# A change to a kernel

A Trainium2 kernel in raw Bass for eight cores. Each change is traced through the code before it is run; then its result is given, and at the end why.

## The inputs

From the reference program:

~~~python
D_MODEL = 2048
BATCH = 1
SEQ = 512
DEPTH = 1
N_MEM = 256
HEAD_DIM = 128
GDN_HEADS = 8
SB_HEADS = 4
MEM_HEADS = 4
GDN_WIDTH = GDN_HEADS * HEAD_DIM
SB_WIDTH = SB_HEADS * HEAD_DIM
MEM_WIDTH = MEM_HEADS * HEAD_DIM
MIX_WIDTH = GDN_WIDTH + SB_WIDTH + MEM_WIDTH
IN_COLS = 4 * GDN_WIDTH + 2 * GDN_HEADS + 3 * SB_WIDTH + MEM_WIDTH
CONV_WIDTH = 4
GDN_CHUNK = 64
SB_BLOCK = 128
PEER_HEADS = 8
PEER_N_KEYS = 128
PEER_N_EXPERTS = PEER_N_KEYS * PEER_N_KEYS
PEER_TOPK = 16
PEER_D_HALF = 128
PEER_D_QUERY = 2 * PEER_D_HALF
PEER_TOKEN_BLOCK = 128
DEEPNORM_ALPHA = (2 * DEPTH) ** 0.25
DEEPNORM_BETA = (8 * DEPTH) ** -0.25
LN_EPS = 1e-5
RMS_EPS = 1e-6
kernel_name = 'hybrid_gdn_stickbreak_mem_peer_deepnorm'
_drawn_inputs = setup_inputs
def setup_inputs(seed: int = 0) -> dict:
    key = jax.random.key(seed)
    ks = jax.random.split(key, 32)
    f32 = jnp.float32
    L = DEPTH
    def nrm(k, shape, scale):
        return jax.random.normal(k, shape, f32) * scale
    def gain(k, shape):
        return 1.0 + 0.02 * jax.random.normal(k, shape, f32)
    def bias(k, shape):
        return 0.02 * jax.random.normal(k, shape, f32)
    dt = jnp.exp(jax.random.uniform(ks[6], (L, GDN_HEADS), f32, math.log(1e-3), math.log(1e-1)))
    return {
        'x': nrm(ks[0], (BATCH, SEQ, D_MODEL), 1.0),
        'mem': nrm(ks[1], (BATCH, N_MEM, D_MODEL), 1.0),
        'ln_emb_w': gain(ks[2], (D_MODEL,)),
        'ln_emb_b': bias(ks[3], (D_MODEL,)),
        'w_in': nrm(ks[4], (L, D_MODEL, IN_COLS), D_MODEL ** -0.5),
        'conv_w': nrm(ks[5], (L, CONV_WIDTH, 3 * GDN_WIDTH), CONV_WIDTH ** -0.5),
        'a_log': jnp.log(jax.random.uniform(ks[7], (L, GDN_HEADS), f32, 1.0, 16.0)),
        'dt_bias': dt + jnp.log(-jnp.expm1(-dt)),
        'gdn_norm_w': gain(ks[8], (L, HEAD_DIM)),
        'sb_norm_w': gain(ks[9], (L, SB_WIDTH)),
        'mem_norm_w': gain(ks[10], (L, MEM_WIDTH)),
        'ln_mem_w': gain(ks[11], (L, D_MODEL)),
        'ln_mem_b': bias(ks[12], (L, D_MODEL)),
        'w_mem_kv': nrm(ks[13], (L, D_MODEL, 2 * MEM_WIDTH), D_MODEL ** -0.5),
        'w_out': nrm(ks[14], (L, MIX_WIDTH, D_MODEL), MIX_WIDTH ** -0.5 * DEEPNORM_BETA),
        'ln1_w': gain(ks[15], (L, D_MODEL)),
        'ln1_b': bias(ks[16], (L, D_MODEL)),
        'peer_wq': nrm(ks[17], (L, D_MODEL, PEER_HEADS * PEER_D_QUERY), D_MODEL ** -0.5),
        'peer_keys1': nrm(ks[18], (L, PEER_N_KEYS, PEER_D_HALF), PEER_D_HALF ** -0.5),
        'peer_keys2': nrm(ks[19], (L, PEER_N_KEYS, PEER_D_HALF), PEER_D_HALF ** -0.5),
        'peer_u': nrm(ks[20], (L, PEER_N_EXPERTS, D_MODEL), D_MODEL ** -0.5),
        'peer_v': nrm(ks[21], (L, PEER_N_EXPERTS, D_MODEL), DEEPNORM_BETA),
        'ln2_w': gain(ks[22], (L, D_MODEL)),
        'ln2_b': bias(ks[23], (L, D_MODEL)),
    }
def setup_inputs(seed=0):
    import zlib
    import numpy as np
    out = dict(_drawn_inputs(seed))
    spreads = {}
    factors = {'gdn_norm_w': 3.017,
     'sb_norm_w': 3.048,
     'mem_norm_w': 2.969,
     'ln2_w': 2.826,
     'ln2_b': 2.879}
    for name, (base, spread) in spreads.items():
        noise = np.random.default_rng([zlib.crc32(name.encode()), seed]).standard_normal(out[name].shape)
        drawn = base * np.exp(spread * noise) if base else spread * noise
        out[name] = __import__('jax').numpy.asarray(drawn.astype(out[name].dtype))
    for name, factor in factors.items():
        out[name] = (out[name] * factor).astype(out[name].dtype)
    return out
~~~

## The kernel

This version passes the check below. Parts that the changes do not touch are left out, as marked.

~~~python
from contextlib import ExitStack, contextmanager
import numpy as np
import concourse.bass as bass
from concourse import mybir
F32 = mybir.dt.float32
F32R = mybir.dt.float32r
U32 = mybir.dt.uint32
ALU = mybir.AluOpType
ACT = mybir.ActivationFunctionType
AX_X = mybir.AxisListType.X
CORES = 8
P = 128
# ... lines 13 to 18 left out
KD = D // P
M = 256
MB = M // P
GH, SH, MH = 8, 4, 4
# ... lines 23 to 31 left out
STEPS = PH * PICKS
# ... lines 33 to 75 left out
EARLY_X, EDGED = KD - 2, 12
# ... lines 77 to 116 left out
class Core:
    def __init__(self, nc, ctx, dram):
# ... lines 119 to 126 left out
        self.ident = sb("ident", [P, P])
# ... lines 128 to 131 left out
        self.both = sb("both", [P, P])
# ... lines 133 to 136 left out
        self.bank = ctx.enter_context(nc.psum_tensor("bank", [P, 8, 512], F32))
# ... lines 138 to 160 left out
    def x_bank(self, k):
        return self.bank[:, (k + 1) % 4, :]
    def x_high(self, act, k, s_y, s_hi):
        scale, bias = self.ln_columns[:, W_EMB, k:k + 1], self.ln_columns[:, B_EMB, k:k + 1]
        act.activation(self.turned[:, k % 4, :], self.x_bank(k), ACT.Identity, scale=scale, bias=bias).then_inc(s_y, 1)
        act.activation(self.act_hi[:, k, :], self.x_bank(k), ACT.Identity, scale=scale, bias=bias).then_inc(s_hi, 1)
# ... lines 167 to 195 left out
        before, n = EARLIER[c][-1:], SLOT[c]
# ... lines 197 to 244 left out
            w = (w_lo if term == 2 else w_hi)[:, k * P:(k + 1) * P]
            x = (lo if term == 1 else hi)[:, k, :]
            mm = pe.matmul(out, w, x, start=(m == 0), stop=(m == SPLIT_MM - 1))
            if m == SPLIT_MM - 1:
                mm.then_inc(self.s_split_used, 1)
    def project_memory(self, pe, accs, c, hi, lo, part=(0, KQ)):
        w_hi, w_lo = self.parts(c)
        first, last = c < len(accs) // MB, c >= UNITS_MEM - len(accs) // MB
        for i in range(*part):
            k, cols = KQ * (c // 2) + i, slice(i * COLS, (i + 1) * COLS)
            if i == 0:
                self.wait_split(pe, c)
            for n in range(MB):
                tokens = slice(n * P, (n + 1) * P)
                for term, (x, w) in enumerate(((hi, w_hi), (lo, w_hi), (hi, w_lo))):
                    mm = pe.matmul(accs[MB * (c % 2) + n], x[:, k, tokens], w[:, cols], start=(first and i == 0 and term == 0),
                                   stop=(last and i == KQ - 1 and term == 2))
        if part[1] == KQ:
            mm.then_inc(self.s_split_used, 1)
    def project_plain(self, pe, out, c, x, part=(0, PLAIN_MM)):
        for k in range(*part):
            if k == 0:
                self.wait_loaded(pe, c)
            mm = pe.matmul(out, self.slot(c)[:, k * P:(k + 1) * P], x[:, k, :], start=(k == 0), stop=(k == PLAIN_MM - 1))
            if k == PLAIN_MM - 1:
                mm.then_inc(self.s_plain_used, 1)
def constants(core, pool, filled, cut):
    for tile in (core.ident, core.both):
        pool.memset(tile[:, :], 0.0).then_inc(filled, 1)
    for tile in (core.ones, core.tri_le, core.tri_ge):
        pool.memset(tile[:, :], 1.0).then_inc(filled, 1)
    pool.memset(core.half_neg[:, :], -0.5).then_inc(filled, 1)
    pool.wait_ge(filled, 6)
    pool.affine_select(out=core.ident[:, :], in_=core.ident[:, :], compare_op=ALU.not_equal, fill=1.0,
                       base=0, pattern=[[-1, P]], channel_multiplier=1).then_inc(cut, 1)
    pool.affine_select(out=core.tri_le[:, :], in_=core.tri_le[:, :], compare_op=ALU.is_ge, fill=0.0,
                       base=0, pattern=[[1, P]], channel_multiplier=-1).then_inc(cut, 1)
    pool.affine_select(out=core.tri_ge[:, :], in_=core.tri_ge[:, :], compare_op=ALU.is_ge, fill=0.0,
                       base=0, pattern=[[-1, P]], channel_multiplier=1).then_inc(cut, 1)
    for n, shift in enumerate((-OWN, 0, OWN)):
        if n:
            pool.wait_ge(cut, 3 + n)
        pool.affine_select(out=core.both[:, :], in_=core.both[:, :], compare_op=ALU.not_equal, fill=1.0,
                           base=shift, pattern=[[-1, P]], channel_multiplier=1).then_inc(cut, 1)
class LayerNorm:
    def __init__(self, core, ctx, name, slots):
        nc = core.nc
        f = lambda n, shape: ctx.enter_context(nc.sbuf_tensor(name + n, [P, slots] + shape, F32))
        self.core, self.slots = core, slots
        self.stats, self.mean_var = ctx.enter_context(nc.sbuf_tensor(name + "_stats", [P, DB, 6], F32)), f("_mean_var", [2])
        columns = f("_columns", [2])
        self.var, self.rstd = (columns[:, :, i:i + 1] for i in range(2))
        self.s_var, self.s_rstd, self.s_scaled = (
            phase_semaphore(nc, ctx, name + n) for n in ("_var_ready", "_rstd_ready", "_rows_scaled"))
    def statistics(self, dve, chain, n, x):
        for q in range(DB):
            chain.mark(dve.bn_stats(self.stats[:, q, :], x[:, q * COLS:(q + 1) * COLS]))
        chain.wait()
    def variance(self, dve, chain, n, rows=P):
        m = n % self.slots
        chain.link(dve.bn_aggr(self.mean_var[0:rows, m, :], self.stats[0:rows, :, :]))
        dve.tensor_scalar(self.var[0:rows, m, :], self.mean_var[0:rows, m, 1:2], LN_EPS, None, ALU.add).then_inc(self.s_var, 1)
    def power(self, pool, n, rows=P):
        m = n % self.slots
        pool.wait_ge(self.s_var, n + 1)
        pool.tensor_tensor(self.rstd[0:rows, m, :], self.var[0:rows, m, :], self.core.half_neg[0:rows, 0:1], ALU.pow).then_inc(self.s_rstd, 1)
    def normalize(self, dve, n, x, signal):
        m = n % self.slots
        dve.wait_ge(self.s_rstd, n + 1)
        dve.tensor_scalar(x, x, self.mean_var[:, m, 0:1], self.rstd[:, m, :], ALU.subtract, ALU.mult).then_inc(signal, 1)
    def center(self, dve, out, x, weight, rows=P):
        dve.scalar_tensor_tensor(out=out, in0=x, scalar=self.mean_var[0:rows, 0, 0:1], in1=weight,
                                 op0=ALU.subtract, op1=ALU.mult).then_inc(self.s_scaled, 1)
    def finish(self, dve, n, x, bias, signal, rows=P):
        dve.wait_ge(self.s_scaled, n + 1)
        dve.scalar_tensor_tensor(out=x, in0=x, scalar=self.rstd[0:rows, 0, :], in1=bias,
                                 op0=ALU.mult, op1=ALU.add).then_inc(signal, 1)
def embed(core):
    nc, dram = core.nc, core.dram
    tiles = [("mem", b) for b in range(MB)] + [("x", b) for b in range(TB)]
# ... lines 325 to 330 stand in the diff
        def sem(name):
            return phase_semaphore(nc, ctx, "embed_" + name)
        mem_hi, mem_lo = sb("mem_hi", [P, KD, M], F32R), sb("mem_lo", [P, KD, M], F32R)
        params = core.ln_columns
        rows = [core.act_lo_raw[:, 0, :], core.act_lo_raw[:, 1, :], core.h1[:, :], core.act_lo_raw[:, 3, :], core.act_hi_raw[:, 3, :], core.raw[:, 5, :]]
        ln = LayerNorm(core, ctx, "ln_in", len(tiles))
        s_filled, s_cut = sem("const_filled"), sem("const_cut")
        s_params, s_real, s_chain = sem("params_loaded"), sem("real_loaded"), sem("dve_chain")
        s_row, s_normed = [sem(f"rows_loaded{r}") for r in range(len(rows))], sem("rows_normed")
        s_mem_turned, s_mem_y, s_mem_hi, s_mem_lo = (sem("mem_" + n) for n in ("turned", "weighed", "high", "low"))
        s_turned, s_y, s_x_hi, s_x_lo = (sem("x_" + n) for n in ("turned", "weighed", "high", "low"))
        s_own, s_edges = sem("own_copied"), sem("edges_cleared")
        block = ctx.enter_context(nc.Block())
        def row(n):
            return rows[n]
        def mem_bank(u):
            return core.bank[:, u % BANKS, :].rearrange("p (k n) -> p k n", k=2)
        def x_bank(k):
            return core.x_bank(k)
        accs = core.memory_accs()
        def mem_y(k):
            return core.turned[:, k % RING, 0:M]
        def weight(kind, k):
            return params[:, kind, k:k + 1]
        @block.sync
        def _(sp):
            def load_rows(n):
                kind, b = tiles[n]
                sp.dma_start(row(n), dram[kind][b * P:(b + 1) * P, :]).then_inc(s_row[n], 16)
            load_rows(0)
            load_rows(1)
            sp.dma_start(params[:, :, :], dram["ln_columns"].rearrange("p (i k) -> p i k", i=4)).then_inc(s_params, 16)
            core.load_unit(sp, 0)
            load_rows(2)
            core.load_unit(sp, 1)
            load_rows(3)
            core.load_unit(sp, 2)
            load_rows(4)
            load_rows(5)
            sp.dma_start(core.real[:, :], dram["real_rows"]).then_inc(s_real, 16)
            sp.dma_start(core.real_edge[:, :, :].rearrange("p n t -> p (n t)"), dram["real_edges"].partition_broadcast(P)).then_inc(s_real, 16)
            for c in (3, 4, 5, FIRST, ATT0 + SQ_UNIT[1], 6, 7, ATT0 + SQ_UNIT[0]):
                core.load_unit(sp, c)
            sp.wait_ge(s_turned, KD)
            for c in range(FIRST + 1, ATT0 + RAW):
                core.load_unit(sp, c)
        @block.gpsimd
        def _(pool):
            constants(core, pool, s_filled, s_cut)
            for n in range(len(tiles)):
                ln.power(pool, n)
        @block.tensor
        def _(pe):
            def turn_mem(u):
                if u >= BANKS:
                    pe.wait_ge(s_mem_hi, 2 * (u - BANKS + 1))
                for i in range(2):
                    for n in range(MB):
                        k = 2 * u + i
                        mm = pe.transpose(mem_bank(u)[:, i, n * P:(n + 1) * P], row(n)[:, k * P:(k + 1) * P], core.ident[:, :])
                mm.then_inc(s_mem_turned, 1)
            def turn(k):
                if k >= BANKS:
                    pe.wait_ge(s_x_hi, k - BANKS + 1)
                for b in range(TB):
                    mm = pe.transpose(x_bank(k)[:, b * P:(b + 1) * P], row(MB + b)[:, k * P:(k + 1) * P], core.ident[:, :])
                mm.then_inc(s_turned, 1)
            def project(c, part=(0, KQ)):
                if part[0] == 0 and c % 2 == 0:
                    pe.wait_ge(s_mem_lo, KQ * (c // 2 + 1))
                core.project_memory(pe, accs, c, mem_hi, mem_lo, part)
            pe.wait_ge(s_cut, 6)
            pe.wait_ge(s_normed, MB)
            for u in range(MEM_PAIRS // 2):
                turn_mem(u)
            project(0)
            for u in range(MEM_PAIRS // 2, MEM_PAIRS):
                turn_mem(u)
            for c in range(1, 5):
                project(c)
            pe.wait_ge(s_mem_hi, KD)
            pe.wait_ge(s_normed, len(tiles))
            for k in range(4):
                turn(k)
            project(5)
            for k in range(4, 8):
                turn(k)
            project(6, (0, KQ - 1))
            for k in range(8, 12):
                turn(k)
            project(6, (KQ - 1, KQ))
            project(7, (0, KQ // 2))
# ... lines 423 to 428 stand in the diff
                act.wait_ge(s_mem_turned, k // 2 + 1)
                if k >= RING:
                    act.wait_ge(s_mem_lo, k - RING + 1)
                src = mem_bank(k // 2)[:, k % 2, :]
                act.activation(mem_y(k), src, ACT.Identity, scale=weight(W_MEM, k), bias=weight(B_MEM, k)).then_inc(s_mem_y, 1)
                act.activation(mem_hi[:, k, :], src, ACT.Identity, scale=weight(W_MEM, k), bias=weight(B_MEM, k)).then_inc(s_mem_hi, 1)
            def x_parts(k):
                act.wait_ge(s_turned, k + 1)
                if k < RING:
                    act.wait_ge(s_mem_lo, KD)
                else:
                    act.wait_ge(s_x_lo, k - RING + 1)
                    act.wait_ge(s_own, k - RING + 1)
                core.x_high(act, k, s_y, s_x_hi)
            act.wait_ge(s_params, 16)
            core.split_hi(act, 0)
            for k in range(4):
                mem_parts(k)
            core.split_hi(act, 1)
            for k in range(4, 12):
                mem_parts(k)
            core.split_hi(act, 2)
            core.split_hi(act, 3)
            for k in range(12, KD):
                mem_parts(k)
            for c in range(4, 7):
                core.split_hi(act, c)
            for k in range(4):
                x_parts(k)
            core.split_hi(act, 7)
            for k in range(4, 12):
                x_parts(k)
            core.split_hi(act, FIRST)
            for k in range(12, EARLY_X):
                x_parts(k)
        @block.vector
        def _(dve):
            chain = Chain(dve, s_chain)
            def statistics(n):
                dve.wait_ge(s_row[n], 16)
                ln.statistics(dve, chain, n, row(n))
                ln.variance(dve, chain, n)
            def normalize(n):
                ln.normalize(dve, n, row(n), s_normed)
            def mem_low(some):
                for k in some:
                    dve.wait_ge(s_mem_hi, k + 1)
                    dve.tensor_tensor(mem_lo[:, k, :], mem_y(k), mem_hi[:, k, :].bitcast(F32), ALU.subtract).then_inc(s_mem_lo, 1)
            def x_low(some):
                for k in some:
                    dve.wait_ge(s_x_hi, k + 1)
                    core.x_low(dve, k, s_x_lo, s_own)
            statistics(0)
            statistics(1)
            normalize(0)
            normalize(1)
            core.split_lo(dve, 0)
            mem_low(range(0, 4))
            statistics(2)
            mem_low(range(4, 8))
            core.split_lo(dve, 1)
            normalize(2)
            statistics(3)
            core.split_lo(dve, 2)
            normalize(3)
            mem_low(range(8, 12))
            core.split_lo(dve, 3)
            statistics(4)
            mem_low(range(12, 14))
            normalize(4)
            core.split_lo(dve, 4)
            statistics(5)
            mem_low(range(14, KD))
            normalize(5)
            core.split_lo(dve, 5)
            core.split_lo(dve, 6)
            x_low(range(0, 4))
            core.split_lo(dve, 7)
            x_low(range(4, 12))
            core.split_lo(dve, FIRST)
            dve.wait_ge(s_real, 32)
            dve.wait_ge(s_x_lo, EDGED)
            dve.wait_ge(s_own, EDGED)
            core.clear_edges(dve, 0, EDGED, s_edges)
            x_low(range(EDGED, EARLY_X))
def attention(core):
    nc, dram = core.nc, core.dram
    bank = core.bank
    with phase(nc) as ctx:
        def sb(name, shape, dt=F32):
            return ctx.enter_context(nc.sbuf_tensor(name, shape, dt))
        def sem(name):
            return phase_semaphore(nc, ctx, "attention_" + name)
        PAIRS = SH // 2
        MEM, STICK = 0, 1
        sq, mq, sv = sb("sq", [P, 2, OWN]), sb("mq", [P, 2, OWN]), sb("sv", [P, T])
        svt, zt = sb("svt", [P, 2, TB, P]), sb("zt", [P, T])
        z, absz, soft = (sb(n, [P, TB, 2, OWN]) for n in ("z", "absz", "soft"))
        neg_max, row_sum, inv_sum = (sb(n, [OWN, 2]) for n in ("neg_max", "row_sum", "inv_sum"))
        prob, prob_t = sb("prob", [OWN, 2, M]), sb("prob_t", [P, 2, MB, OWN])
        o = sb("att_o", [OWN, 2, 2, P])
        o_sq = prob[:, :, :].rearrange("p h (k n) -> p h k n", k=2)
        ms, rstd = (sb(n, [OWN, 4]) for n in ("att_ms", "att_rstd"))
        before, not_before = sb("before", [P, OWN]), sb("not_before", [P, OWN])
        norm_w = sb("att_norm_w", [P, MH + SH])
        wg, wg_parts = sb("wg", [P, KD, 2 * GH]), sb("wg_parts", [P, KD, 2, 2 * GH], F32R)
        s_g_in, s_g_split = sem("gates_in"), sem("gates_split")
        s_params, s_const = sem("params_loaded"), sem("masks_made")
        s_sq, s_mq, s_sv = (sem(f"{n}_copied") for n in ("sq", "mq", "sv"))
        s_spread, s_spread_hi, s_zt = sem("queries_spread"), sem("spread_high"), sem("zt_copied")
        s_z, s_z_sb, s_abs, s_exp, s_ln, s_soft, s_masked = (
            sem(n) for n in ("z_turned", "z_copied", "abs_z", "exp_abs", "ln_one_plus", "softplus", "softplus_masked"))
        s_after, s_arg, s_arg_masked, s_att = (sem(n) for n in ("suffix_sums", "log_weight", "log_weight_masked", "weights"))
        s_scores, s_max, s_exps, s_inv, s_prob = (sem(n) for n in ("mem_scores", "mem_max", "mem_exps", "mem_inverse", "mem_probs"))
        s_svt, s_svt_sb, s_probt, s_probt_sb = (sem(n) for n in ("sv_turned", "svt_copied", "probs_turned", "prob_t_copied"))
        s_own_rows, s_kept = sem("own_turned"), sem("own_kept")
        s_x_y, s_x_hi, s_x_lo, s_x_own, s_edges = (sem("x_" + n) for n in ("weighed", "high", "low", "own_copied", "edges_cleared"))
        s_k_rows, s_k_turned, s_k_copied, s_v_copied = (sem("mem_" + n) for n in ("k_rows_copied", "k_turned", "k_copied", "v_copied"))
        s_o, s_o_sb, s_o_sq, s_ms, s_rstd, s_on, s_turned, s_ot = (
            sem(n) for n in ("o_ready", "o_copied", "square_sums", "mean_squares", "o_rstd", "o_normed", "o_turned", "o_weighed"))
        block = ctx.enter_context(nc.Block())
        def unit(kind, s):
            return ATT0 + kind[s]
        def spread_unit(p):
            return unit(KT_UNIT, 2 * p + 1)
        own = core.act_own[:, :, PAD:PAD + OWN]
        SQ_PS, MQ_PS = (bank[:, 0, i * P:(i + 1) * P].rearrange("p (h n) -> p h n", h=2) for i in range(2))
        OT_PS = bank[:, 0, 2 * P:4 * P].rearrange("p (h k n) -> p h k n", h=2, k=2)
        SPREAD_PS = [bank[:, 1, :], bank[:, 2, :]]
        Z_PS, AFTER_PS = (bank[:, b, :].rearrange("p (b h n) -> p b h n", b=TB, h=2) for b in (1, 2))
        SV_PS, ZT_PS = [bank[:, b, :] for b in (2, 3, 3, 4)], bank[:, 4, :]
        SVT_PS = bank[:, 5, :]
        SCORE_PS = bank[0:OWN, 6, :].rearrange("p (h t) -> p h t", h=2)
        PROBT_PS = bank[:, 6, 0:2 * MB * OWN].rearrange("p (h b n) -> p h b n", h=2, b=MB)
        O_PS = bank[0:OWN, 7, :].rearrange("p (h k n) -> p h k n", h=2, k=2)
        OWN_PS = [bank[0:OWN, b, :] for b in (6, 7, 4, 5)]
        accs = core.memory_accs()
        def k_bank(pair):
            return bank[:, 4 + pair, :].rearrange("p (h t) -> p h t", h=2)
        def flat(tile):
            return tile.rearrange("p b h n -> p (b h n)")
        def piece(tile, r):
            return tile[:, r * PIECE:(r + 1) * PIECE]
        def over_heads(mask):
            return mask.unsqueeze(1).to_broadcast([P, 2, OWN])
        k_rows = core.mk[:, :, :].rearrange("p h t -> p (h t)").rearrange("p (n d) -> p n d", n=MB)
        FIRST_PART, SECOND_PART = 3, 27
        @block.sync
        def _(sp):
            sp.dma_start(norm_w[:, :], dram["att_norm_w"]).then_inc(s_params, 16)
            sp.dma_start(wg[:, :, :], dram["w_gates"]).then_inc(s_g_in, 16)
            for c in range(ATT0 + RAW, GDN0 + RAW):
                core.load_unit(sp, c)
            sp.wait_ge(s_params, 16)
        @block.tensor
        def _(pe):
            def stick_queries(p):
                if p:
                    pe.wait_ge(s_sq, p)
                for h in range(2):
                    core.project_plain(pe, SQ_PS[:, h, :], unit(SQ_UNIT, 2 * p + h), own)
            def memory_query(p, h):
                if h == 0 and p:
                    pe.wait_ge(s_mq, p)
                core.project_plain(pe, MQ_PS[:, h, :], unit(MQ_UNIT, 2 * p + h), own)
            def spread(p, r):
                if r == 0:
                    pe.wait_ge(s_sq, p + 1)
                    for h in range(2):
                        core.wait_loaded(pe, unit(KT_UNIT, 2 * p + h))
                    if p:
                        pe.wait_ge(s_z_sb, p)
                        pe.wait_ge(s_soft, p)
                elif r == 1 and p:
                    pe.wait_ge(s_arg, p)
                elif r == 1:
                    pe.wait_ge(s_sv, 1)
                elif r >= 2:
                    pe.wait_ge(core.s_lo, PIECES * ORDER[spread_unit(p)] + r - 1)
                out = SPREAD_PS[r % 2].rearrange("p (k h n) -> p k h n", k=KD // PIECES, h=2)
                for i in range(KD // PIECES):
                    k = KD // PIECES * r + i
                    for h in range(2):
                        mm = pe.matmul(out[:, i, h, :], core.slot(unit(KT_UNIT, 2 * p + h))[:, k * P:(k + 1) * P], sq[:, h, :], start=True, stop=True)
                        if h == 0 and k == KD - 1:
                            mm.then_inc(core.s_plain_used, 1)
                mm.then_inc(s_spread, 1)
            def meet_x(p, part):
                core.project_split(pe, ZT_PS, spread_unit(p), core.act_hi, core.act_lo, part)
            def values(s, part=(0, SPLIT_MM)):
                if part[0] == 0:
                    if s == 2:
                        pe.wait_ge(s_sv, s)
                    elif s == 3:
                        pe.wait_ge(s_zt, PAIRS)
                core.project_split(pe, SV_PS[s], unit(SV_UNIT, s), core.act_hi, core.act_lo, part)
            def turn_z(p):
                pe.wait_ge(s_zt, p + 1)
                for j in range(TB):
                    mm = pe.transpose(Z_PS[:, j, :, :].rearrange("p h n -> p (h n)"), zt[:, j * P:(j + 1) * P], core.ident[:, :])
                mm.then_inc(s_z, 1)
            def suffix_sums(p):
                pe.wait_ge(s_masked, p + 1)
                for j in range(TB):
                    for jj in range(j, TB):
                        mm = pe.matmul(AFTER_PS[:, j, :, :].rearrange("p h n -> p (h n)"), (core.tri_ge if jj == j else core.ones)[:, :],
                                       soft[:, jj, :, :].rearrange("p h n -> p (h n)"), start=(jj == j), stop=(jj == TB - 1))
                mm.then_inc(s_after, 1)
            def scores(p):
                pe.wait_ge(s_mq, p + 1)
                if p:
                    pe.wait_ge(s_probt_sb, p)
                for h in range(2):
                    mm = pe.matmul(SCORE_PS[:, h, :], mq[:, h, :], core.mk[:, 2 * p + h, :], start=True, stop=True)
                mm.then_inc(s_scores, 1)
            def turn_values(s):
                pe.wait_ge(s_sv, s + 1)
                if s:
                    pe.wait_ge(s_svt_sb, s)
                for j in range(TB):
                    mm = pe.transpose(SVT_PS[:, j * P:(j + 1) * P], sv[:, j * P:(j + 1) * P], core.ident[:, :])
                mm.then_inc(s_svt, 1)
            def turn_probs(p):
                pe.wait_ge(s_prob, p + 1)
                for h in range(2):
                    for j in range(MB):
                        mm = pe.transpose(PROBT_PS[:, h, j, :], prob[:, h, j * P:(j + 1) * P], core.ident[0:OWN, 0:OWN])
                mm.then_inc(s_probt, 1)
            def outputs(p):
                pe.wait_ge(s_probt_sb, p + 1)
                if p:
                    pe.wait_ge(s_ot, 8 * p)
                pe.wait_ge(s_att, p + 1)
                pe.wait_ge(s_svt_sb, 2 * p + 2)
                for h in range(2):
                    s = 2 * p + h
                    for j in range(MB):
                        pe.matmul(O_PS[:, h, MEM, :], prob_t[:, h, j, :], core.mv[:, j, s * P:(s + 1) * P], start=(j == 0), stop=(j == MB - 1))
                    for j in range(TB):
                        mm = pe.matmul(O_PS[:, h, STICK, :], z[:, j, h, :], svt[:, h, j, :], start=(j == 0), stop=(j == TB - 1))
                mm.then_inc(s_o, 1)
            def gates(some):
                for k in some:
                    for term, x in enumerate((core.act_hi, core.act_lo)):
                        pe.matmul(bank[0:4 * GH, GATES_BANK, :], wg_parts[:, k, :, :].rearrange("p a n -> p (a n)"), x[:, k, :],
                                  start=(k == 0 and term == 0), stop=(k == KD - 1 and term == 1))
            def turn_memory_keys():
                pe.wait_ge(s_k_rows, MB)
                for pair in range(MH // 2):
                    for i in range(2):
                        for n in range(MB):
                            mm = pe.transpose(k_bank(pair)[:, i, n * P:(n + 1) * P], k_rows[:, n, (2 * pair + i) * P:(2 * pair + i + 1) * P], core.ident[:, :])
                mm.then_inc(s_k_turned, 1)
            def turn_own():
                pe.wait_ge(s_v_copied, MB)
                for q in range(DB):
                    if q == 2:
                        pe.wait_ge(s_k_copied, MH // 2)
                    for j in range(4):
                        mm = pe.transpose(OWN_PS[q][:, j * P:(j + 1) * P], core.act_own[:, 4 * q + j, PAD:PAD + OWN], core.ident[:, :])
                    mm.then_inc(s_own_rows, 1)
            def turn_outputs(p):
                pe.wait_ge(s_on, p + 1)
                for h in range(2):
                    for kind in (MEM, STICK):
                        mm = pe.transpose(OT_PS[:, h, kind, :], o[:, h, kind, :], core.ident[0:OWN, 0:OWN])
                mm.then_inc(s_turned, 1)
            values(0, (0, 3 * EDGED))
            pe.wait_ge(s_edges, 3)
            stick_queries(0)
            values(0, (3 * EDGED, SPLIT_MM))
            turn_memory_keys()
            turn_own()
            for p in range(PAIRS):
                if p:
                    stick_queries(p)
                    turn_probs(p - 1)
                    turn_values(2 * p - 1)
                for r in range(PIECES):
                    spread(p, r)
                memory_query(p, 0)
                memory_query(p, 1)
                if p:
                    outputs(p - 1)
                else:
                    pe.wait_ge(s_kept, DB)
                meet_x(p, (0, SPLIT_MM // 2))
                scores(p)
                if p:
                    turn_outputs(p - 1)
                else:
                    turn_values(0)
                meet_x(p, (SPLIT_MM // 2, SPLIT_MM))
                values(p + 1, (0, FIRST_PART))
                turn_z(p)
                values(p + 1, (FIRST_PART, SECOND_PART))
                suffix_sums(p)
                values(p + 1, (SECOND_PART, SPLIT_MM))
            values(SH - 1, (0, FIRST_PART))
            turn_values(SH - 2)
            turn_probs(PAIRS - 1)
# ... lines 730 to 742 stand in the diff
            def copied(c, dst, src, signal, scale=1.0):
                core.wait_used(act, c)
                act.activation(dst, src, ACT.Copy, scale=scale).then_inc(signal, 1)
            def spread_high(p, r):
                n = ORDER[spread_unit(p)]
                if r == 0:
                    act.wait_ge(core.s_split_used, n - 1)
                act.wait_ge(s_spread, PIECES * p + r + 1)
                ins = act.activation(piece(core.parts(spread_unit(p))[0], r), SPREAD_PS[r % 2], ACT.Copy)
                ins.then_inc(s_spread_hi if r < PIECES - 1 else core.s_hi, 1)
            def take_values(s):
                if s:
                    act.wait_ge(s_svt, s)
                copied(unit(SV_UNIT, s), sv[:, :], SV_PS[s], s_sv)
            def take_turned_values(s):
                act.wait_ge(s_svt, s + 1)
                if s >= 2:
                    act.wait_ge(s_o, s // 2)
                for j in range(TB):
                    ins = act.activation(svt[:, s % 2, j, :], blocks(SVT_PS)[:, j, :], ACT.Copy, scale=core.real[:, j:j + 1])
                ins.then_inc(s_svt_sb, 1)
            def take_turned_probs(p):
                act.wait_ge(s_probt, p + 1)
                if p:
                    act.wait_ge(s_o, p)
                act.activation(prob_t[:, :, :, :], PROBT_PS, ACT.Copy).then_inc(s_probt_sb, 1)
            for k in range(EARLY_X, KD):
                core.x_high(act, k, s_x_y, s_x_hi)
            for n in range(MB):
                act.activation(k_rows[:, n, :], accs[n], ACT.Copy).then_inc(s_k_rows, 1)
            for n in range(MB):
                act.activation(core.mv[:, n, :], accs[MB + n], ACT.Copy).then_inc(s_v_copied, 1)
            act.wait_ge(s_g_in, 16)
            act.activation(wg_parts[:, :, 0, :], wg[:, :, :], ACT.Copy).then_inc(s_g_split, 1)
            for p in range(PAIRS):
                if p:
                    take_values(2 * p - 1)
                copied(unit(SQ_UNIT, 2 * p + 1), sq[:, :, :], SQ_PS, s_sq, SCALE)
                if p:
                    take_turned_probs(p - 1)
                    take_turned_values(2 * p - 1)
                else:
                    take_values(0)
                    act.wait_ge(s_k_turned, 1)
                    for pair in range(MH // 2):
                        act.activation(core.mk[:, 2 * pair:2 * pair + 2, :], k_bank(pair), ACT.Copy).then_inc(s_k_copied, 1)
                for r in range(PIECES):
                    spread_high(p, r)
                copied(unit(MQ_UNIT, 2 * p + 1), mq[:, :, :], MQ_PS, s_mq, SCALE)
                core.split_hi(act, unit(SV_UNIT, p + 1))
                if p == 0:
                    take_turned_values(0)
                if p:
                    act.wait_ge(s_z, p)
                copied(spread_unit(p), zt[:, :], ZT_PS, s_zt)
                act.wait_ge(s_z, p + 1)
                if p:
                    act.wait_ge(s_o, p)
                act.activation(flat(z[:, :, :, :]), flat(Z_PS), ACT.Copy).then_inc(s_z_sb, 1)
                act.wait_ge(s_abs, p + 1)
                act.activation(flat(absz[:, :, :, :]), flat(absz[:, :, :, :]), ACT.Exp, scale=-1.0).then_inc(s_exp, 1)
                act.wait_ge(s_exp, p + 1)
                act.activation(flat(absz[:, :, :, :]), flat(absz[:, :, :, :]), ACT.Ln, bias=1.0).then_inc(s_ln, 1)
                if p:
                    core.split_hi(act, unit(SV_UNIT, SH - 1))
                act.wait_ge(s_max, p + 1)
                for h in range(2):
                    act.activation(prob[:, h, :], SCORE_PS[:, h, :], ACT.Exp, bias=neg_max[:, h:h + 1], accum_out=row_sum[:, h:h + 1]).then_inc(s_exps, 1)
                act.wait_ge(s_arg_masked, p + 1)
                act.activation(flat(z[:, :, :, :]), flat(z[:, :, :, :]), ACT.Exp).then_inc(s_att, 1)
            take_values(SH - 2)
            core.split_hi(act, GDN0 + U_K)
            take_turned_values(SH - 2)
            take_turned_probs(PAIRS - 1)
            take_values(SH - 1)
            core.split_hi(act, GDN0 + U_V)
            take_turned_values(SH - 1)
        @block.vector
        def _(dve):
            def spread_low(p, r):
# ... lines 823 to 847 left out
            def weigh(p):
                dve.wait_ge(s_turned, p + 1)
                for h in range(2):
                    s = 2 * p + h
                    for kind, head in ((MEM, GH + SH + s), (STICK, GH + s)):
                        hi, lo = core.o_parts[:, head, 0, :], core.o_parts[:, head, 1, :]
                        w = norm_w[:, 2 * s + kind:2 * s + kind + 1]
                        dve.tensor_scalar(hi, OT_PS[:, h, kind, :], w, None, ALU.mult).then_inc(s_ot, 1)
                        dve.wait_ge(s_ot, 8 * p + 4 * h + 2 * kind + 1)
                        dve.scalar_tensor_tensor(out=lo, in0=OT_PS[:, h, kind, :], scalar=w, in1=hi.bitcast(F32), op0=ALU.mult,
                                                 op1=ALU.subtract).then_inc(s_ot, 1)
            for k in range(EARLY_X, KD):
                dve.wait_ge(s_x_hi, k - EARLY_X + 1)
# ... lines 861 to 864 left out
            core.clear_edges(dve, EDGED, KD, s_edges)
# ... lines 866 to 871 left out
            for p in range(PAIRS):
# ... lines 873 to 893 left out
            norm(PAIRS - 1)
            scale_outputs(PAIRS - 1)
            weigh(PAIRS - 1)
        @block.gpsimd
        def _(pool):
# ... lines 899 to 901 left out
            pool.tensor_tensor(before[:, :], core.tri_le[:, P - OWN:P], core.ident[:, P - OWN:P], ALU.subtract).then_inc(s_const, 1)
# ... lines 903 to 905 left out
            for p in range(PAIRS):
# ... lines 907 to 918 left out
            power(PAIRS - 1)
def delta_net(core):
    nc, dram = core.nc, core.dram
    bank = core.bank
    Q, K, V, Z = U_Q, U_K, U_V, U_Z
    with phase(nc) as ctx:
# ... lines 925 to 969 left out
        s_o_mm, s_o, s_o_sq, s_ms, s_rstd, s_on, s_o_turned, s_ot = (
# ... lines 971 to 997 left out
        QK_PS, O_PS, OT_PS = bank[:, 4, 0:OWN], bank[0:OWN, 4, P:2 * P], bank[:, 4, 2 * P:2 * P + OWN]
# ... lines 999 to 1018 left out
        def _(pe):
            def turn_keys(h):
# ... lines 1021 to 1023 left out
                for n in range(TB):
                    mm = pe.transpose(chunk(bank[:, 6, :], n), chunk(y_k, n), core.ident[:, :])
# ... lines 1026 to 1047 left out
            def mix(n):
# ... lines 1049 to 1061 left out
                if EARLY_HEADS[i] == GH - 2 and d == 0:
                    pe.wait_ge(s_ot, GH - 1)
# ... lines 1064 to 1083 left out
            def turn_outputs(h):
                pe.wait_ge(s_on, h + 1)
                pe.transpose(OT_PS, o[:, :], core.ident[0:OWN, 0:OWN]).then_inc(s_o_turned, 1)
            def turn(h):
# ... lines 1088 to 1094 left out
                for n in range(TB):
                    mm = pe.transpose(chunk(bank[:, 7, :], n), chunk(y_v, n), core.ident[:, :])
# ... lines 1097 to 1101 left out
                for lv in range(LEVELS):
                    if lv:
# ... lines 1104 to 1111 left out
                        if lv == 1 and h:
                            turn_outputs(h - 1)
# ... lines 1114 to 1153 left out
            for b in range(TB):
                for part in range(2):
                    mm = pe.matmul(bank[:, 5, b * 2 * GH:(b + 1) * 2 * GH], ab_t[:, b * P:(b + 1) * P],
                                   core.ident[0:4 * GH, part * 2 * GH:(part + 1) * 2 * GH], start=(part == 0), stop=(part == 1))
# ... lines 1158 to 1162 left out
            pe.transpose(bank[0:TB * GH, 2, P:2 * P], gbeta[:, :, :].rearrange("p b h -> p (b h)"), core.ident[:, :]).then_inc(s_g_sums, 1)
# ... lines 1164 to 1173 left out
            for d in range(DB):
                if d == DB // 2:
                    turn_outputs(GH - 1)
# ... lines 1177 to 1274 left out
        def _(dve):
# ... lines 1276 to 1326 left out
            def apply_gate(h):
                dve.wait_ge(s_o_turned, h + 1)
                if h == GH - 1:
                    dve.scalar_tensor_tensor(out=core.o_last[:, :, :], in0=twice(OT_PS), scalar=norm_w[:, 0:1], in1=twice(y_z[:, :]),
                                             op0=ALU.mult, op1=ALU.mult).then_inc(s_ot, 1)
                else:
                    hi, lo = core.o_parts[:, h, 0, :], core.o_parts[:, h, 1, :]
                    chain.link(dve.scalar_tensor_tensor(out=y_z[:, :], in0=OT_PS, scalar=norm_w[:, 0:1], in1=y_z[:, :],
                                                        op0=ALU.mult, op1=ALU.mult))
                    chain.link(dve.tensor_copy(hi, y_z[:, :]))
                    dve.tensor_tensor(lo, y_z[:, :], hi.bitcast(F32), ALU.subtract).then_inc(s_ot, 1)
# ... lines 1338 to 1343 left out
            def turn(h):
# ... lines 1345 to 1352 left out
                for lv in range(LEVELS):
                    if lv == 0:
                        dve.wait_ge(s_low, h + 1)
                        chain.link(dve.tensor_tensor(blocks(inv_t[:, :]), blocks(low_t[:, :]), over_blocks(level_mask[:, 0, :]), ALU.mult))
                        dve.tensor_tensor(blocks(inv_t[:, :]), blocks(inv_t[:, :]), over_blocks(core.ident[:, :]), ALU.add).then_inc(s_xt, 1)
# ... lines 1358 to 1395 left out
                    if lv == 1:
# ... lines 1397 to 1399 left out
                        if h:
                            dve.wait_ge(s_ot, h)
# ... lines 1402 to 1560 left out
def mix_out(core, h1_t, keys, s_keys):
    nc, dram, h1 = core.nc, core.dram, core.h1
    bank = core.bank
    with phase(nc) as ctx:
# ... lines 1565 to 1574 left out
        WARM = 12
# ... lines 1576 to 1583 left out
        def _(pe):
# ... lines 1585 to 1589 left out
            for i in range(WARM):
                pe.matmul(bank[:, 4 + LAST, 0:P], core.ident[:, :], core.ident[:, :], start=True, stop=True)
            for d in range(DB):
                pe.wait_ge(s_normed, d + 1)
                for j in range(QUARTER_KD):
                    k = QUARTER_KD * d + j
                    mm = pe.transpose(bank[:, 4 + d, j * P:(j + 1) * P], h1[:, k * P:(k + 1) * P], core.ident[:, :])
# ... lines 1597 to 1629 left out
def experts(core, h1_t, keys, s_keys):
    nc, dram, h1 = core.nc, core.dram, core.h1
    bank = core.bank
# ... lines 1633 to 1635 left out
    with phase(nc) as ctx:
# ... lines 1637 to 1648 left out
        expert, gates = sb("expert", [P, STEPS], U32), sb("gates", [P, STEPS])
# ... lines 1650 to 1769 left out
        def _(dve):
# ... lines 1771 to 1788 left out
            def route(h):
# ... lines 1790 to 1812 left out
                for rows, mine in halves:
                    dve.tensor_scalar(gates[rows, here], gate[rows, mine], inv[rows, :], None, ALU.mult).then_inc(s_gates, 1)
# ... lines 1815 to 1819 left out
            def weigh(g):
# ... lines 1821 to 1823 left out
                dve.tensor_tensor(weights[:, here], dots[:, here], gates[:, here], ALU.mult).then_inc(s_weights, 1)
# ... lines 1825 to 1892 left out
        core = Core(nc, ctx, dram)
# ... lines 1894 to 1948 left out
    for core in range(CORES):
# ... lines 1950 to 1963 left out
~~~

## The check

Each version is built for the chip and then run in the instruction-level simulator with its race detector on. The run must end, and the outputs must be finite and agree with the reference within bounds. A version can fail by a data race, a semaphore race, a deadlock, NaN or inf, wrong values, a read of memory that it has not written, or a refusal by the build. The simulator fills memory that was never written with NaN and refuses most reads of bytes that still belong to an earlier tile.

## Change 1, to the kernel above

~~~diff
--- before.py
+++ after.py
@@ -325,6 +325,7 @@
     BANKS, RING = 4, 4
     MEM_PAIRS = KD // 2
     FIRST = ATT0 + SV_UNIT[0]
+    WARM = 5
     with phase(nc) as ctx:
         def sb(name, shape, dt=F32):
             return ctx.enter_context(nc.sbuf_tensor(name, shape, dt))
@@ -423,6 +424,9 @@
             for k in range(12, KD):
                 turn(k)
             project(7, (KQ // 2, KQ))
+            pe.wait_ge(s_x_hi, EDGED + 1)
+            for i in range(WARM):
+                pe.matmul(core.x_bank(EDGED)[:, 0:P], core.ident[:, :], core.ident[:, :], start=True, stop=True)
         @block.scalar
         def _(act):
             def mem_parts(k):
@@ -730,13 +734,14 @@
             values(SH - 1, (FIRST_PART, SPLIT_MM))
             pe.wait_ge(s_probt_sb, PAIRS)
             pe.wait_ge(s_g_split, 2)
-            gates(range(0, KD // 2))
+            gates(range(0, KD // 4))
             turn_values(SH - 1)
+            gates(range(KD // 4, KD // 2))
+            outputs(PAIRS - 1)
             gates(range(KD // 2, KD))
-            outputs(PAIRS - 1)
+            turn_outputs(PAIRS - 1)
             pe.wait_ge(s_sq, PAIRS)
             core.project_plain(pe, bank[:, 0, 0:PAD + OWN], GDN0 + U_Q, core.act_own[:, :, :])
-            turn_outputs(PAIRS - 1)
         @block.scalar
         def _(act):
             act.preload_act_table_set("natural_log_exp_and_others")
~~~

### Trace

1. The hunks in order.
   - Embed, constant: `WARM = 5`.
   - Embed, PE tail: a wait `s_x_hi >= EDGED + 1`, then five matmuls of `core.ident` by itself into `core.x_bank(EDGED)[:, 0:P]`, with no increment.
   - Attention, PE tail: `gates` is cut at 4 and 8. `outputs(PAIRS - 1)` (bank 7) moves ahead of the last eight gate steps. `turn_outputs(PAIRS - 1)` (bank 0) moves ahead of `pe.wait_ge(s_sq, PAIRS)` and the `GDN0 + U_Q` projection (bank 0). No wait is removed.

2. Warm bank. `EDGED` is 12, and `x_bank(12)` is bank (12+1)%4 = 1, columns 0:128. Tiles 13, 14 and 15 use banks 2, 3 and 0. Tiles 14 and 15, still to be read in attention because `EARLY_X` = 14, are therefore untouched. Do any readers of bank 1 remain? `x_high` reads the bank twice, and the second read increments `s_x_hi`. ScalarE's queue is strict FIFO, so a count of 13 covers both reads of tile 12. The next ScalarE read, tile 13, is on bank 2. `turn(k)` frees a bank on `s_x_hi` alone, so that count is the bank's release. This access is ordered.

3. Can the new PE wait hang? Count 13 needs `x_parts(12)`. That needs `s_turned` 13, `s_x_lo` 9 and `s_own` 9. `turn(12)` precedes the wait on PE, and DVE issues `x_low(range(4, 12))` before its edge work. `split_hi(act, FIRST)` comes earlier on ScalarE. Its body is left out, but all of embed's projections are already issued ahead of the wait. The printed lines show no cycle.

4. Are the warm operands legal and written? `core.ident` is FP32 [128,128] in SBUF, made before `pe.wait_ge(s_cut, 6)`. The output is 128 fp32 columns in one bank, with `start=True`. The next printed use of bank 1 is `SPREAD_PS[0]`, written by PE matmuls with `start=True`, and PE writes land in issue order. Leftover values are overwritten there, and ScalarE reads only after `s_spread`.

5. Gates split. The ranges 0..3, 4..7 and 8..15 cover all 16 steps once; `start` falls at k=0 and `stop` at k=15. `turn_values(3)` writes bank 5 between parts, as it did before. `outputs(1)` now also falls inside the open group, writing bank 7 with `start=True`. Would it clear the gates' bits? Only if `GATES_BANK` were 7. That definition is left out, so nothing is concluded.

6. `outputs(1)` waits for `s_probt_sb` 2, `s_ot` 8, `s_att` 2 and `s_svt_sb` 4. `turn_values(3)` is issued before it, and ScalarE's last `take_turned_values(3)` needs `s_svt` 4 and `s_o` 1, the latter from `outputs(0)`. This does not wait on itself.

7. Bank 0, new order. `turn_outputs(1)` waits for `s_on` 2, transposes four blocks into `OT_PS = bank[:, 0, 2 * P:4 * P]`, and increments `s_turned` to 2. DVE's `weigh(1)` then starts: `dve.wait_ge(s_turned, p + 1)`, followed by eight instructions reading `OT_PS`, each pair tied by `s_ot`, ending at `s_ot` 16. PE meanwhile goes on to `core.project_plain(pe, bank[:, 0, 0:PAD + OWN], ...)`, which writes bank 0 on all 128 partitions.

8. Does a wait separate these two? PE's `pe.wait_ge(s_sq, PAIRS)` counts ScalarE's query copies, and `spread(1, 0)` already waited for `s_sq` 2, so it passes at once. `wait_loaded` inside `project_plain` concerns the weights' arrival. The only PE wait on `s_ot` before this is `8 * p` = 8, in `outputs(1)`, which covers `weigh(0)` and not `weigh(1)`. DVE likewise waits for nothing from the projection.

9. Are disjoint columns enough? The projection uses the low columns and `OT_PS` uses 256:512, so no byte overlaps. The Trainium skill's PSUM page says a TensorE write and a VectorE read in one bank and quadrant collide even at disjoint columns, and that guarding must be by bank × quadrant. Both accesses span all partitions, so all four quadrants are shared.

10. The old order closed this: the projection was issued before the transposes, and matmuls complete in program order, so `s_turned` 2 implied that the projection had finished. The swap removes that. In time, sixteen-odd matmuls follow the transposes directly while DVE runs eight chained reads, so overlap is expected, barring a late weight load, which orders nothing.

11. Weighing: the warm matmuls close, the gates split rests on an unseen bank number, and the swap leaves a PE write and DVE reads on bank 0 unordered. `start=True` clears only bits, so `OT_PS` data would survive; the fault is the bank conflict. The forecast is a data race of the PSUM-bank kind in the attention tail.

Verdict before the run: it fails with a data race (chance of passing: 6 in 100).

### Result

The version failed with a data race.

~~~text
PsumBankConflict: PSUM bank conflict (core 0): DVE READ(bank) and the earlier PE WRITE(bank) both use PSUM bank 0, partitions 0-31, and nothing orders them: the earlier instruction is PE instruction #927 and engine DVE is only synchronized with PE instructions through #917.
Prior Instruction I-1543 :  PE Matmult out=[dt.float32@bank_set:[[4096, 128], [1, 67]]] in=[dt.float32@act_own_set+603:[[1072, 128], [1, 67]], dt.float32@w_raw_set+1152:[[12288, 128], [1, 128]]] start_tensor_calc=False stop_tensor_calc=False tile_size=(128, 128) tile_position=(0, 0) 
Current Instruction I-1778 : DVE TensorScalarPtr wait:S[attention_o_turned]>=2 out=[dt.float32r@o_parts_set+1792:[[2048, 128], [1, 64]]] in=[dt.float32@bank_set+256:[[4096, 128], [1, 64]], dt.float32@att_norm_w_set+4:[[8, 128], [1, 1]]] op0=AluOpType.mult reverse0=False op1=AluOpType.bypass reverse1=False apply_transpose=False is_tensor_scalar_addr=False is_scalar_tensor_tensor=False is_tensor_tensor_scan=False negate_second_output=False  update:S[attention_o_weighed]++1
~~~

## Trying a fix

Steps 7 to 9 found this: PE #927 is the `GDN0 + U_Q` projection into bank 0, and DVE I-1778 is `weigh(1)` behind `attention_o_turned` 2, ordered only through #917. PE must await `s_ot` 8 × 2 = 16 before projecting, which keeps the early transposes.

~~~diff
--- before.py
+++ after.py
@@ -742,4 +742,5 @@
             turn_outputs(PAIRS - 1)
             pe.wait_ge(s_sq, PAIRS)
+            pe.wait_ge(s_ot, 8 * PAIRS)
             core.project_plain(pe, bank[:, 0, 0:PAD + OWN], GDN0 + U_Q, core.act_own[:, :, :])
         @block.scalar
~~~

The last instruction of `weigh(1)` brings `s_ot` to 16, so every DVE read of `OT_PS` precedes the projection. `weigh(1)` needs only `s_turned` 2 from PE, which is already issued, and `norm` and `scale_outputs` must have run to raise `s_on`, so no cycle appears. The remaining risk is a fault hidden in `delta_net`, whose left-out lines may rest on the old order. That risk looks small. Chance of passing: 90 in 100.

The patched version passed the check.

The run confirms that PE's wait for `s_ot` 16 orders `weigh(1)`'s reads before the projection; the patched version was not run on a chip. The patch cures the fault and keeps every move of change 1. It gives up the overlap of the projection with those reads. Issuing the projection before `turn_outputs(PAIRS - 1)` again is another place, but undoes that move. That `scale_outputs` raises `s_on` is a guess at left-out lines.

## Why change 1 failed

The deciding rule is the one that step 9 takes from the Trainium skill's PSUM page: two engines are kept apart by bank and quadrant, not by bytes. Before change 1 the projection was issued ahead of the transposes, so `s_turned` 2 covered it as well.

A run on a chip would be harmed where the accesses overlap in time: the page reports `PSUM_COLLISION`, status 1004, and wrong reads even at disjoint columns (not run).

The trace in hindsight. The forecast was right. Steps 8 and 9 decided it, and both hold.

Step 5 left `GATES_BANK` open, step 3 the body of `split_hi`, and step 8 read `wait_loaded` by its name. The patched version keeps the warm matmuls, the gates split and the early `turn_outputs(PAIRS - 1)`, so the simulator found no fault in them once the wait was there; on a chip they were not run.

To carry over. When a PE write is moved behind a PE instruction whose semaphore releases a VectorE or ScalarE access, check whether the write and that access use one PSUM bank and quadrant, and if they do, let a wait order them; disjoint columns do not help, and the order that the earlier issue gave is gone.
